# A change to a kernel

A Trainium2 kernel in raw Bass. Each change is traced through the code before it is run; then its result is given, and at the end why.

## The inputs

From the reference program:

~~~python
D_MODEL = 1024
BATCH = 1
SEQ = 512
DEPTH = 2
GRID_W = 64
CTX_LEN = 256
EPS = 1e-6
F_GROUPS = 4
F_GROUP_DIM = D_MODEL // 16
F_WIDTH = F_GROUPS * F_GROUP_DIM
M_HEADS = 4
M_HEAD_DIM = 3 * D_MODEL // 32
M_WIDTH = M_HEADS * M_HEAD_DIM
M_CHUNK = 64
K_CONV = 5
A_HEADS = 4
A_NOPE = 64
A_ROPE = 32
A_V = 3 * D_MODEL // 32
A_WIDTH = A_HEADS * A_V
Q_LORA = D_MODEL // 4
KV_LORA = D_MODEL // 8
Q_BLOCK = 128
ROPE_THETA = 10000.0
MLP_HIDDEN = 4 * D_MODEL
IN_WIDTHS = (F_WIDTH, M_WIDTH, M_WIDTH, M_WIDTH, M_WIDTH, 4 * M_HEADS, Q_LORA, KV_LORA, A_ROPE)
IN_WIDTH = F_WIDTH + 4 * M_WIDTH + 4 * M_HEADS + Q_LORA + KV_LORA + A_ROPE
MIX_WIDTH = F_WIDTH + M_WIDTH + A_WIDTH
HEAD_DIM = 64
A_Q_HEADS = 8
A_KV_HEADS = 2
B_GROUPS = ((128, 1), (512, 4), (2048, 16))
B_HEADS = 4
N_B = len(B_GROUPS)
D_FF = 4 * D_MODEL
A_Q_W = A_Q_HEADS * HEAD_DIM
A_KV_W = A_KV_HEADS * HEAD_DIM
B_W = B_HEADS * HEAD_DIM
IN_W = sum(IN_SIZES)
_drawn_inputs = setup_inputs
def setup_inputs(seed=0):
    out = dict(first_inputs(seed))
    for name, value in second_inputs(seed + 1).items():
        if name != "x":
            out[name + "_2"] = value
    return out
def setup_inputs(seed=0):
    import zlib
    import numpy as np
    out = dict(_drawn_inputs(seed))
    spreads = {}
    factors = {'g_norm1': 8.0,
     'g_norm2': 4.667,
     'g_mlstm': 8.0,
     'g_q_norm': 8.0,
     'g_kv_norm': 8.0,
     'g_final': 3.007,
     'g_mix_2': 4.308,
     'q_norm_a_2': 8.0,
     'k_norm_a_2': 8.0,
     'q_norm_b_2': 8.0,
     'k_norm_b_2': 8.0}
    for name, (base, spread) in spreads.items():
        noise = np.random.default_rng([zlib.crc32(name.encode()), seed]).standard_normal(out[name].shape)
        drawn = base * np.exp(spread * noise) if base else spread * noise
        out[name] = __import__('jax').numpy.asarray(drawn.astype(out[name].dtype))
    for name, factor in factors.items():
        out[name] = (out[name] * factor).astype(out[name].dtype)
    return out
~~~

## The kernel

This version passes the check below. Parts that the changes do not touch are left out, as marked.

~~~python
from contextlib import ExitStack, contextmanager
import concourse.bass as bass
from concourse import mybir
P = 128
D = 1024
KC = D // P
S = 512
C = 256
T_ALL = S + C
NT = S // P
NTC = T_ALL // P
EPS = 1e-6
MH, MD = 4, 96
NOPE, ROPE, AV = 64, 32, 96
FG = 64
HID = 4096
GRP = 512
# ... lines 18 to 22 left out
PB, PG1, PG2, PGQ, PGKV, PBI, PBF, PCONV, PGM = 0, 48, 56, 64, 66, 67, 68, 69, 109
PQA, PKA, PQB = 64, 65, 66
MODT = 24
MASK_COLS = 2 * 448 + 2 * P
MOD_FIRST, MOD_RING = 6, 3
MOD_EARLY, MOD_NORM, MOD_FOLD = 14, 4, 6
ARENA = 15360
N_PHASES = 1 + 2 * 5 + 1 + 2 * 2 + 1
F32 = mybir.dt.float32
F32R = mybir.dt.float32r
ALU = mybir.AluOpType
ACT = mybir.ActivationFunctionType
AX = mybir.AxisListType
class Tally:
# ... lines 37 to 41 left out
        for i, per in self.frames:
# ... lines 43 to 45 left out
    def next(self, key, k=1):
        self.count[key] = self.count.get(key, 0) + k
        return self._value(key)
    def now(self, key, more=0):
        return self._value(key) + more
    @contextmanager
    def loop(self, n, name):
        where = (self.name, *self.path, name)
        per = self.per_pass.get(where, {})
# ... lines 55 to 64 left out
        assert per in ({}, step), where
# ... lines 66 to 70 left out
def program(nc, io, per_pass):
    with ExitStack() as ctx:
# ... lines 73 to 77 left out
        h_hi = sb("h_hi", [P, KC, T_ALL], F32R)
        h_lo = sb("h_lo", [P, KC, T_ALL], F32R)
# ... lines 80 to 86 left out
        ones = sb("ones", [P, P])
        prm = sb("prm", [P, PCOLS])
        cact = sb("cact", [P, 4, KC, 2])
        mod = sb("mod", [P, 48, 2])
        gain = sb("gain", [P, 2, KC, 2])
        gfin = sb("gfin", [P, KC])
        eps = sb("eps", [P, 1])
        small = sb("small", [P, 80])
        mxg = sb("mxg", [P, 32])
        pp = [ctx.enter_context(nc.psum_tensor(f"pair{i}", [P, PAIR_COLS], F32)) for i in range(4)]
        H32, U32 = h_hi[:].bitcast(F32), u_hi[:].bitcast(F32)
# ... lines 98 to 114 left out
        tile_used = sem("tile_used")
        job_act = sem("job_for_act")
        job_dve = sem("job_for_dve")
        pair_free = [sem(f"pair_free{i}") for i in range(4)]
# ... lines 119 to 125 left out
        mod_used = sem("mod_used")
        act_dve = sem("act_dve")
        act_pool = sem("act_pool")
        act_pe = sem("act_pe")
        dve_act = sem("dve_act")
        dve_pe = sem("dve_pe")
# ... lines 132 to 141 left out
        sq_free = sem("square_free")
# ... lines 143 to 154 left out
        x_done = sem("x_chunk_final")
        h_ready = sem("h_chunk_ready")
        gates_in = sem("gates_in_sbuf")
        last_sq = sem("last_square")
        mod_folded = sem("mod_folded")
# ... lines 160 to 184 left out
        fold_ring = [area(4 * T_ALL + i * S, 2, 256) for i in range(MOD_RING)]
        n_sq = [area(i * T_ALL, T_ALL) for i in range(2)]
        n_acc = area(2 * T_ALL, T_ALL)
        n_r = area(3 * T_ALL, T_ALL)
        n_t = [area((4 + i) * T_ALL, T_ALL) for i in range(4)]
# ... lines 190 to 275 left out
        gate = [area(i * KC * S, KC, S) for i in range(2)]
# ... lines 277 to 284 left out
        def bank(b):
            return pp[b // 2][:, (b % 2) * S:(b % 2 + 1) * S]
# ... lines 287 to 309 left out
        def dil_mask(n):
            at, k = ((0, 448), (448, 448), (896, P), (896 + P, P))[n]
            m = d_mask[:, at:at + k].unsqueeze(1)
            return m.to_broadcast([P, 2, k]) if n < 2 else m.unsqueeze(1).to_broadcast([P, 2, NT, P])
# ... lines 314 to 319 stand in the diff
            return v.rearrange("p (a b) -> p a b", b=256)
# ... lines 321 to 344 left out
        def _(sp):
# ... lines 346 to 376 left out
        def _(pe):
# ... lines 378 to 384 left out
            def barrier():
                pe.drain().then_inc(phase, 1)
                pe.wait_ge(phase, t.next(phase, 4))
                pe.sem_inc(phase_seen, 1)
            def take_pair(p):
                pe.wait_ge(pair_free[p], t.next(pair_free[p]))
            def pair_read(p):
                pe.wait_ge(pair_free[p], t.now(pair_free[p], 1))
            def tile():
                slot = t.tile % 2
                t.tile += 1
                pe.wait_ge(w_lo_done, t.next("w_pe") + 2)
                return w_hi[slot], w_lo[slot]
            def passes(w, r):
                return ((w[0], r[0]), (w[0], r[1]), (w[1], r[0]))
            def feature_job(w, kc, rows, c0, m, width, rhs, n, p, signal, k_wait=None):
                take_pair(p)
                for k in range(kc):
                    if k_wait:
                        k_wait(k)
                    for i, (a, b) in enumerate(passes(w, rhs)):
                        for lo, hi in segments(n):
                            mm = pe.matmul(pp[p][0:m, lo:hi], a[0:rows, k * width + c0:k * width + c0 + m],
# ... lines 408 to 413 stand in the diff
                    for c, out in enumerate(outs):
                        for i, (a, b) in enumerate(passes(w, H)):
                            for lo, hi in segments(n):
                                mm = pe.matmul(out[:, lo:hi], a[:, k * 256 + c * P:k * 256 + (c + 1) * P], b[:, k, lo:hi],
                                               start=(k == 0 and i == 0), stop=(k == KC - 1 and i == 2))
                        if k == KC - 1:
                            mm.then_inc(signals[c], 1)
# ... lines 421 to 426 left out
            U, H = (u_hi, u_lo), (h_hi, h_lo)
# ... lines 428 to 435 left out
            def folded_products(tiles, i, s, sums, vectors):
                for c in range(2):
                    for v in range(vectors):
                        out = pp[3][:, bass.ds(i * (4 * tiles) + (S + s * 4 + c * 2 + v), 3 - vectors)]
                        mm = pe.matmul(out, sums[:, v, c * P:(c + 1) * P], ones[:, 0:3 - vectors], start=True, stop=True)
                return mm
            def first_mod():
                pe.wait_ge(dve_pe, t.next(dve_pe))
                rows = (pp[0], pp[1], pp[0], pp[2])
                def folded(f):
                    pe.wait_ge(fold_done, f + 1)
                    for c in range(2):
                        for v in range(2):
                            at = S + (MODT - MOD_FOLD + f) * 4 + c * 2 + v
# ... lines 450 to 468 left out
            def turn(g, rows, blocks):
                pe.wait_ge(rows_in, t.next(rows_in))
                for c in range(blocks):
                    at = S + 16 * g + 2 * c
                    mm = pe.transpose(pp[3][:, at:at + 2], rows[:, c * P:(c + 1) * P], ident[0:2, 0:2])
                mm.then_inc(rows_turned, 1)
            def norm(n):
                barrier()
                pe.wait_ge(dve_pe, t.next(dve_pe))
                plain_job(0, [(pp[0][:, a:b], ones[:], n_acc[:, a:b], True, False) for a, b in segments(n)], None)
                pe.wait_ge(last_sq, t.next(last_sq))
                for a, b in segments(n):
                    mm = pe.matmul(pp[0][:, a:b], ones[:], n_sq[1][:, a:b], start=False, stop=True)
                mm.then_inc(job_act, 1)
            def norm_mod():
                take_pair(3)
                for ti in range(14, 18):
                    out = pp[2][0:2, ti % 4 * 256:(ti % 4 + 1) * 256] if ti < 16 else \
                        pp[3][0:2, (ti - 16) * 256:(ti - 15) * 256]
                    mod_row(ti, (2, 3, 4, 2)[ti - 14], out)
            def h_wait(k):
                pe.wait_ge(h_ready, t.next(h_ready))
# ... lines 491 to 501 left out
            def first_down(w, n):
                def part(c, ks):
# ... lines 504 to 511 left out
                for c in range(2):
                    take_pair(c + 1)
# ... lines 514 to 526 stand in the diff
                for half in range(2):
# ... lines 528 to 550 stand in the diff
                    turn(3, rows_first, 8)
                    turn(4, rows_last, 4)
# ... lines 553 to 639 left out
            def mla(n):
# ... lines 641 to 741 left out
                mm.then_inc(job_act, 1)
# ... lines 743 to 748 left out
                def part(c, heads):
# ... lines 750 to 757 left out
                for c in range(3):
                    take_pair(c)
                    part(c, range(3))
                pe.wait_ge(mla_y, t.next(mla_y))
                for c in range(3):
# ... lines 763 to 771 stand in the diff
                    if k_wait:
                        k_wait(k)
                    for i, (a, b) in enumerate(passes(w, H)):
# ... lines 775 to 777 left out
            def bank_rope(slot, sq, qg):
                pair_read(slot)
                take_pair(2)
# ... lines 781 to 789 stand in the diff
                    for k in ks:
                        for n, (a, b) in enumerate(passes(w, H)):
                            mm = pe.matmul(bank(1), a[:, k * 256 + P:(k + 1) * 256], b[:, k, 0:S],
                                           start=(k == 0 and n == 0), stop=(k == KC - 1 and n == 2))
                    return mm
                def turned():
# ... lines 796 to 798 left out
                    mm.then_inc(job_act, 1)
# ... lines 800 to 825 left out
                def outputs(s):
# ... lines 827 to 830 left out
                    for kv in range(2):
                        mm = pe.matmul(bank(4 + 2 * (j % 2) + kv), g_va[kv][:, c, :], g_p[s % 3][:, kv, :],
                                       start=(c == 0), stop=(c == NT - 1))
# ... lines 834 to 840 stand in the diff
                bank_product(w, 0, 256, 0, job_act)
                bank_rope(1, g_sq[1], g_qg[1])
                bank_product(w, P, 256, 1, tile_used)
                bank_rope(0, g_sq[0], g_qg[0])
                t.next(rope_done)
                early, late = range(2), range(2, NT)
# ... lines 847 to 854 left out
                by_feature(w, range(4, KC)).then_inc(tile_used, 1)
# ... lines 856 to 860 left out
                pe.wait_ge(max_done, t.now(max_done, 2))
# ... lines 862 to 874 left out
            def dilated():
# ... lines 876 to 882 left out
                def scores(n, b, by_key):
# ... lines 884 to 888 left out
                    first = True
# ... lines 890 to 1014 left out
            def gates():
# ... lines 1016 to 1021 left out
                pe.wait_ge(dve_pe, t.next(dve_pe))
                for _ in range(4):
                    w = tile()
                    for c in range(2):
# ... lines 1026 to 1031 left out
                                                   stop=(k == ks[-1] and i == 2))
                        mm.then_inc(tile_used if c else job_dve, 1)
# ... lines 1034 to 1062 stand in the diff
        def _(act):
            t = Tally(act, "act", per_pass)
            for p in range(4):
                act.sem_inc(pair_free[p], 1)
            act.sem_inc(st_probs, 2)
            def barrier():
                act.drain().then_inc(phase, 1)
                act.wait_ge(phase, t.next(phase, 4))
                act.sem_inc(phase_seen, 1)
            def finish(ins, *signals):
                ins.then_inc(own_act, 1)
                act.wait_ge(own_act, t.next(own_act))
                for s in signals:
                    act.sem_inc(s, 1)
            def split():
                slot = t.tile % 2
                t.tile += 1
                act.wait_ge(raw_in[slot], t.next(raw_in[slot], 16))
                act.wait_ge(tile_used, t.next("split"))
                act.activation(w_hi[slot][:], raw[slot][:], ACT.Copy).then_inc(w_hi_done, 1)
            def job(last=False):
                if last:
                    act.wait_ge(tile_used, t.now("split", 1))
                else:
                    act.wait_ge(job_act, t.next(job_act))
# ... lines 1088 to 1097 left out
            def first_mod():
# ... lines 1099 to 1106 left out
                def rows(g, p):
# ... lines 1108 to 1125 left out
            def late_rows():
                act.wait_ge(mod_used, MOD_FIRST + 18)
# ... lines 1128 to 1130 left out
                finish(act.activation(rows_last, pp[3][0:2, 0:S], ACT.Copy), pair_free[3], rows_in)
            def square(j, n):
# ... lines 1133 to 1145 stand in the diff
                    return
                finish(act.activation(n_r[:, 0:n], pp[0][:, 0:n], ACT.Ln, bias=eps[:, 0:1], scale=1.0 / D), pair_free[0])
                act.activation(n_r[:, 0:n], n_r[:, 0:n], ACT.Exp, scale=-0.5).then_inc(act_dve, 1)
                for j in range(KC):
                    act.wait_ge(dve_act, t.next(dve_act))
                    for s, (a, b) in enumerate(segments(n)):
                        ins = act.activation(h_hi[:, j, a:b], n_t[j % 4][:, a:b], ACT.Identity,
                                             bias=mod[:, 24 * which + j, s:s + 1])
                    ins.then_inc(act_dve, 1)
            def mlp(n, layer):
                def load_ring(i, s):
                    act.wait_ge(mod_folded, t.next(mod_folded))
                    load_mod(layer + 1, mod_ring, i, s)
                def group(i, last):
# ... lines 1160 to 1162 left out
                    for half in range(2):
                        split()
                        for c in range(2):
# ... lines 1166 to 1169 left out
                            act.activation(u_hi[:, 2 * half + c, 0:n], m_r[c][:, 0:n], ACT.Square).then_inc(hid_hi, 1)
                    for half in range(2):
                        split()
                        if half:
# ... lines 1174 to 1180 stand in the diff
                    act.dma_start(prm[:], io["prm"][layer + 1]).then_inc(const_in["prm"], 16)
                    for s in range(MOD_RING):
# ... lines 1183 to 1187 left out
            def fourier_constants():
                act.dma_start(arena[:, 8 * T_ALL:8 * T_ALL + F_CONST], io["fconst"]).then_inc(const_in["fourier"], 16)
            def fourier(n):
# ... lines 1191 to 1194 left out
                for c in range(2):
                    job()
                    act.activation(u_hi[:, c, 0:n], pp[c][:, 0:n], ACT.Copy).then_inc(act_dve, 1)
# ... lines 1198 to 1286 left out
                            act.wait_ge(tile_used, t.now("split", 2 if h + 1 < MH else 1))
# ... lines 1288 to 1296 left out
            def mla(n, layer):
# ... lines 1298 to 1334 left out
                def sums(h):
                    act.wait_ge(mla_used, t.now("mla_base") + NTC * (h + 1) + 3)
                    for i in range(3):
                        ins = act.activation(a_sum[32 * i:32 * i + 32, 0:n], pp[2 + h % 2][96:128, 0:n], ACT.Copy)
                    ins.then_inc(act_dve, 1)
                def high(h):
                    act.wait_ge(dve_act, t.next(dve_act))
                    act.activation(u_hi[0:96, h, 0:n], a_y[:, 0:n], ACT.Copy).then_inc(act_dve, 1)
# ... lines 1343 to 1359 left out
                for s in range(MH * NTC):
# ... lines 1361 to 1366 left out
                    if c == 0 and h:
                        sums(h - 1)
                    if c == 4 and h:
                        high(h - 1)
# ... lines 1371 to 1380 stand in the diff
                act.activation(sq, bank(slot), ACT.Square).then_inc(pair_free[slot], 1)
# ... lines 1382 to 1384 left out
            def gqa():
                act.dma_start(arena[:, 0:B0], io["brope"][0]).then_inc(const_in["gqa"], 16)
                act.activation(g_sel, ident[:], ACT.Copy)
                def scaled(i, slot, last):
                    job(last=last)
                    rope_scaled(slot, PKA if i == 0 else PQA, g_qg[i % 2], g_sq[i % 2])
                def by_feature():
                    job(last=True)
                    act.activation(g_vt, bank(1), ACT.Copy).then_inc(pair_free[1], 1)
# ... lines 1394 to 1417 left out
                def sums(j):
                    act.wait_ge(st_used, t.now("st_base") + 4 * (j + 1) + 3)
                    act.activation(g_sum[0:64, :], bank(4 + 2 * (j % 2))[64:128, :], ACT.Copy)
                    act.activation(g_sum[64:128, :], bank(5 + 2 * (j % 2))[0:64, :], ACT.Copy).then_inc(act_dve, 1)
                def high(j):
                    act.wait_ge(dve_act, t.next(dve_act))
                    act.activation(u6_hi[:, j, :], g_y[j % 2], ACT.Copy).then_inc(act_dve, 1)
# ... lines 1425 to 1437 left out
            def dilated():
# ... lines 1439 to 1471 left out
                def sums():
                    act.wait_ge(dl_used, t.next(dl_used, 4) + 3)
                    act.activation(d_sum[0:64], halves(bank(6)[64:128, :]), ACT.Copy)
                    act.activation(d_sum[64:128], halves(bank(7)[0:64, :]), ACT.Copy).then_inc(act_dve, 1)
                def high(pr):
                    act.activation(halves(u6_hi[:, 4 + pr, :]), d_y[pr], ACT.Copy).then_inc(act_dve, 1)
# ... lines 1478 to 1523 left out
                act.wait_ge(dve_act, t.next(dve_act))
                high(1)
            def gates():
# ... lines 1527 to 1537 left out
                for i in range(4):
                    split()
                    for c in range(2):
                        act.wait_ge(dve_act, t.next(dve_act))
# ... lines 1542 to 1549 stand in the diff
            act.dma_start(gfin[:], io["gfin"]).then_inc(const_in["start"], 16)
            barrier()
            first_mod()
# ... lines 1553 to 1573 stand in the diff
        def _(dve):
            t = Tally(dve, "dve", per_pass)
            dve.sem_inc(w_lo_done, 2)
            dve.sem_inc(sq_free, 2)
            dve.sem_inc(decay_free, 2)
            dve.sem_inc(num_free, 1)
            dve.sem_inc(rope_done, 2)
            dve.sem_inc(max_done, 2)
            dve.sem_inc(st_free, 2)
            dve.sem_inc(dl_unit_free, 1)
            dve.sem_inc(dl_out_free, 1)
            dve.sem_inc(mod_folded, MOD_RING)
            def barrier():
                dve.drain().then_inc(phase, 1)
                dve.wait_ge(phase, t.next(phase, 4))
                dve.sem_inc(phase_seen, 1)
            def finish(ins, *signals):
                ins.then_inc(own_dve, 1)
                dve.wait_ge(own_dve, t.next(own_dve))
                for s in signals:
                    dve.sem_inc(s, 1)
            def split():
                slot = t.tile % 2
                t.tile += 1
                t.next("split")
                dve.wait_ge(w_hi_done, t.next(w_hi_done))
                dve.tensor_tensor(w_lo[slot][:], raw[slot][:], w_hi[slot][:].bitcast(F32), ALU.subtract)\
                   .then_inc(w_lo_done, 1)
            def job(last=False):
                if last:
                    dve.wait_ge(tile_used, t.now("split", 1))
                else:
                    dve.wait_ge(job_dve, t.next(job_dve))
            def heard(k=1):
                dve.wait_ge(act_dve, t.next(act_dve, k))
            def residual(j, n, p, which, squares=False):
# ... lines 1610 to 1620 left out
            def add_square(j, n):
# ... lines 1622 to 1649 left out
            def first_mod():
# ... lines 1651 to 1660 left out
                dve.sem_inc(x_done, KC)
# ... lines 1662 to 1676 left out
            def set_half(which, col):
                at = 24 * which
                finish(dve.tensor_tensor(mod[:, at:at + 24, :],
                                         pp[3][:, S + 48 * which:S + 48 * which + 48].rearrange("p (a b) -> p a b", b=2),
# ... lines 1681 to 1691 stand in the diff
                        add_square(j, n)
                barrier()
                heard()
# ... lines 1695 to 1699 left out
                def scaled(j):
                    if j >= 4:
                        dve.wait_ge(h_ready, t.now(h_ready) - (KC - j + 3))
                    for s, (a, b) in enumerate(segments(n)):
                        ins = dve.scalar_tensor_tensor(n_t[j % 4][:, a:b], x[:, j, a:b], gain[:, which, j, s:s + 1],
                                                       n_r[:, a:b], ALU.mult, ALU.mult)
                    ins.then_inc(dve_act, 1)
                def low(j):
                    heard()
                    for s, (a, b) in enumerate(segments(n)):
                        ins = dve.scalar_tensor_tensor(h_lo[:, j, a:b], n_t[j % 4][:, a:b],
                                                       mod[:, 24 * which + j, s:s + 1], H32[:, j, a:b],
                                                       ALU.add, ALU.subtract)
                    ins.then_inc(h_ready, 1)
# ... lines 1714 to 1720 left out
            def mlp(n, layer):
                def ring_fold(s):
                    if layer < 3:
                        dve.wait_ge(mod_used, t.next(mod_used) + MOD_FIRST - MOD_RING)
                        fold(layer + 1, s, mod_ring[s], fold_ring[s], 2 if layer == 0 else 1, mod_folded)
                def group(last):
                    for half in range(2):
# ... lines 1728 to 1751 stand in the diff
                    dve.wait_ge(rows_turned, 5)
                    dve.wait_ge(fold_used, MOD_FOLD)
                    set_half(1, PG2)
# ... lines 1755 to 1882 left out
            def mla(n):
# ... lines 1884 to 1961 left out
                for h in range(MH):
                    heard()
                    finish(dve.reciprocal(a_sum[:, 0:n], a_sum[:, 0:n]))
                    finish(dve.tensor_tensor(a_y[:, 0:n], pp[2 + h % 2][0:96, 0:n], a_sum[:, 0:n], ALU.mult),
# ... lines 1966 to 1978 stand in the diff
                dve.wait_ge(pool_dve, t.next(pool_dve))
                finish(dve.tensor_tensor(tm, tm, qc, ALU.add))
                heard()
# ... lines 1982 to 1984 left out
            def gqa():
# ... lines 1986 to 1999 left out
                early, late = range(2), range(2, NT)
# ... lines 2001 to 2054 left out
                def scaled(pr):
                    heard()
                    finish(dve.reciprocal(d_sum, d_sum))
                    dve.tensor_tensor(d_y[pr][0:64], halves(bank(6)[0:64, :]), d_sum[0:64], ALU.mult)
                    finish(dve.tensor_tensor(d_y[pr][64:128], halves(bank(7)[64:128, :]), d_sum[64:128], ALU.mult),
                           dl_out_free, *([dve_act] if pr else []))
                def low(pr):
                    heard()
                    finish(dve.tensor_tensor(halves(u6_lo[:, 4 + pr, :]), d_y[pr], halves(U632[:, 4 + pr, :]), ALU.subtract),
                           *([dve_pe] if pr else []))
# ... lines 2065 to 2104 left out
            def gates():
# ... lines 2106 to 2109 left out
                for i in range(4):
                    split()
                    for c in range(2):
# ... lines 2113 to 2115 left out
                        dve.tensor_tensor(a, pp[c][:, 0:S], gate[0][:, j, :], ALU.mult)
                        finish(dve.tensor_tensor(b, pp[c][:, S:2 * S], gate[1][:, j, :], ALU.mult), pair_free[c])
# ... lines 2118 to 2147 stand in the diff
        def _(pool):
            t = Tally(pool, "pool", per_pass)
            pool.sem_inc(hid_full, 2)
            pool.sem_inc(hid_lo, 2)
            def barrier():
                pool.drain().then_inc(phase, 1)
                pool.wait_ge(phase, t.next(phase, 4))
                pool.sem_inc(phase_seen, 1)
            def norm(n):
                barrier()
# ... lines 2158 to 2201 left out
            def rope_cos(part, qg, qc):
                for i in part:
                    pool.wait_ge(act_pool, t.next(act_pool))
                    pool.wait_ge(rope_done, t.next(rope_done))
                    pool.tensor_tensor(qc[i % 2], qg[i % 2], b_cos, ALU.mult).then_inc(pool_dve, 1)
            pool.memset(ones[:], 1.0)
            pool.memset(eps[:], EPS)
# ... lines 2209 to 2222 stand in the diff
                rope_cos(range(5), g_qg, g_qc)
                pool.wait_ge(const_in["dilated"], t.next("dilated", 16))
                rope_cos(range(2), r_qg, r_qc)
# ... lines 2226 to 2232 stand in the diff
    import numpy as np
    k = w.shape[0] // rows
# ... lines 2235 to 2350 left out
        for half in range(2):
# ... lines 2352 to 2376 left out
        first = l < 2
# ... lines 2378 to 2411 left out
def build(nc, arrays, per_pass):
    io = {k: nc.dram_tensor(f"in_{k}_dram", v.shape, F32, kind="ExternalInput").ap() for k, v in arrays.items()}
    io["rows"] = nc.dram_tensor("negm_rows_dram", (36, T_ALL), F32, kind="Internal").ap()
    io["out"] = nc.dram_tensor("out_dram", _OUT, F32, kind="ExternalOutput").ap()
# ... lines 2416 to 2428 left out
~~~

## The check

Each version is built for the chip and then run in the instruction-level simulator with its race detector on. The run must end, and the outputs must be finite and agree with the reference within bounds. A version can fail by a data race, a semaphore race, a deadlock, NaN or inf, wrong values, a read of memory that it has not written, or a refusal by the build. The simulator fills memory that was never written with NaN and refuses most reads of bytes that still belong to an earlier tile. The race detector takes semaphore waits and drains, with what follows from them, as order. Queue order serves between TensorE's matmuls and transposes, except in the row-tile case below; on another engine it does not order a compute instruction's write after an earlier compute instruction's read, whatever the distance. It also counts as data races, when nothing orders them, two engines on one PSUM bank and 32-partition quadrant, reads included; two matmuls from different row tiles of one tiling mode into one bank and quadrant; and two Pool instructions in which different Q7 cores both read or both write the same 16 partitions, the cores being counted from each operand's start partition. A wait on an engine's compute instruction covers its earlier compute instructions. Most reads of SBUF or PSUM bytes last written under another tensor's name are refused, padding included.

## Change 1, to the kernel above

~~~diff
--- before.py
+++ after.py
@@ -314,6 +314,12 @@
         def dil_scores(b, n):
             v = dil_unit(b)
             return v[:, :, 0:448] if n < 2 else v.rearrange("p a (c b) -> p a c b", b=P)
+        def parts_of(n):
+            return [(0, S // 2), (S // 2, S)] if n == S else [(0, S), (S, n)]
+        def tail_pair(f, q):
+            return q if f == 6 else 3 if q == 7 else (2 + q) % 3
+        def late_at(f):
+            return {6: 0, 7: 3} if f == 6 else {4: -1, 5: 0, 6: 1, 7: 3}
         def residue(v):
             return v.rearrange("p (u r) -> p r u", r=NT)
         def halves(v):
@@ -408,6 +414,45 @@
                                            b[0:rows, k, lo:hi], start=(k == 0 and i == 0),
                                            stop=(k == kc - 1 and i == 2))
                 mm.then_inc(signal, 1)
+            def sums(n, part):
+                a, b = parts_of(n)[part]
+                pe.wait_ge(dve_pe, t.next(dve_pe))
+                take_pair(3)
+                pe.matmul(pp[3][:, 0:b - a], ones[:], n_acc[:, a:b], start=True, stop=False)
+                pe.wait_ge(last_sq, t.next(last_sq))
+                pe.matmul(pp[3][:, 0:b - a], ones[:], n_sq[1][:, a:b], start=False, stop=True).then_inc(job_act, 1)
+            def tail_jobs(w, f, kc, rows, width, rhs, n, folds=None):
+                per = KC - f
+                for q in range(2 * per):
+                    a, b = parts_of(n)[q // per]
+                    c, p = q % per, tail_pair(f, q)
+                    take_pair(p)
+                    for k in range(kc):
+                        if q == per and k == kc // 2 and f == 6:
+                            sums(n, 0)
+                        for i, (x_, y_) in enumerate(passes(w, rhs)):
+                            mm = pe.matmul(pp[p][:, 0:b - a], x_[0:rows, k * width + c * P:k * width + (c + 1) * P],
+                                           y_[0:rows, k, a:b], start=(k == 0 and i == 0), stop=(k == kc - 1 and i == 2))
+                    mm.then_inc(tile_used if q == 2 * per - 1 else job_dve, 1)
+                    if q == 1 and folds:
+                        folds()
+                    if q == per and f == 4:
+                        sums(n, 0)
+            def halved_first_jobs(w, outs, n, norm_n, signals):
+                for part, (a, b) in enumerate(parts_of(norm_n)):
+                    if a >= n:
+                        t.next(h_ready, KC)
+                        continue
+                    for k in range(KC):
+                        if part == 0 and k == 6:
+                            sums(norm_n, 1)
+                        h_wait(k)
+                        for c, out in enumerate(outs):
+                            for i, (x_, y_) in enumerate(passes(w, H)):
+                                mm = pe.matmul(out[:, a:b], x_[:, k * 256 + c * P:k * 256 + (c + 1) * P], y_[:, k, a:b],
+                                               start=(k == 0 and i == 0), stop=(k == KC - 1 and i == 2))
+                            if k == KC - 1 and b == n:
+                                mm.then_inc(signals[c], 1)
             def first_jobs(w, outs, n, signals):
                 for k in range(KC):
                     h_wait(k)
@@ -514,13 +559,17 @@
                     part(c, range(3))
                 for c in range(2):
                     part(c, (3,)).then_inc(job_dve, 1)
-            def mlp_group(n, layer, i, first_group):
+            def mlp_group(n, layer, i, first_group, last=False):
+                def folds():
+                    for s in range(MOD_RING):
+                        pe.wait_ge(mod_folded, t.next(mod_folded) + MOD_RING)
+                        folded_products(MOD_RING, i, s, fold_ring[s], 2 if layer == 0 else 1).then_inc(mod_used, 1)
                 for half in range(2):
                     w = tile()
                     if first_group and half == 0:
                         take_pair(0)
                         take_pair(1)
-                        first_jobs(w, (pp[0], pp[1]), n, (job_act, tile_used))
+                        halved_first_jobs(w, (pp[0], pp[1]), n, n, (job_act, tile_used))
                         continue
                     for c in range(2):
                         feature_job(w, KC, P, c * P, P, 256, H, n, (2 * half + c) % 3, tile_used if c else job_act)
@@ -528,23 +577,29 @@
                     w = tile()
                     if half == 0:
                         first_down(w, n)
+                    elif last and layer in (0, 2):
+                        tail_jobs(w, 4, 4, P, 512, U, n, folds)
+                        return
                     for c in range(2 if half == 0 else 0, 4):
+                        if half and last and c == 2 and layer < 3:
+                            folds()
                         feature_job(w, 4, P, c * P, P, 512, U, n, (4 * half + c + 1) % 3,
                                     tile_used if c == 3 else job_dve)
-                if layer < 3:
-                    for s in range(MOD_RING):
-                        pe.wait_ge(mod_folded, t.next(mod_folded) + MOD_RING)
-                        folded_products(MOD_RING, i, s, fold_ring[s], 2 if layer == 0 else 1).then_inc(mod_used, 1)
+                if layer < 3 and not last:
+                    folds()
             def mlp(n, layer):
                 mlp_group(n, layer, 0, True)
                 with t.loop(HID // GRP - 2, f"mlp{layer}") as i:
                     mlp_group(n, layer, i + 1, False)
-                mlp_group(n, layer, HID // GRP - 1, False)
+                mlp_group(n, layer, HID // GRP - 1, False, True)
             def fourier(n):
                 w = tile()
                 take_pair(0)
                 take_pair(1)
-                first_jobs(w, (pp[0], pp[1]), n, (job_act, tile_used))
+                if n == S:
+                    halved_first_jobs(w, (pp[0], pp[1]), n, T_ALL, (job_act, tile_used))
+                else:
+                    first_jobs(w, (pp[0], pp[1]), n, (job_act, tile_used))
                 pair_read(0)
                 pair_read(1)
                 if n > S:
@@ -763,9 +818,7 @@
                     part(c, (3,)).then_inc(job_dve, 1)
                 take_pair(3)
                 part(3, range(MH)).then_inc(tile_used, 1)
-                w = tile()
-                for c in range(4):
-                    feature_job(w, MH, 96, c * P, P, 512, U, n, c, tile_used if c == 3 else job_dve)
+                tail_jobs(tile(), 4, MH, 96, 512, U, n)
             def bank_product(w, c0, width, slot, signal, k_wait=None):
                 take_pair(slot)
                 for k in range(KC):
@@ -781,9 +834,7 @@
                 pe.matmul(bank(2), b_blk, sq, start=True, stop=True).then_inc(job_act, 1)
                 take_pair(3)
                 pe.matmul(bank(3), b_perm, qg, start=True, stop=True).then_inc(job_dve, 1)
-            def gqa():
-                for p in range(4):
-                    pair_read(p)
+            def gqa(layer):
                 def by_feature(w, ks):
                     if 0 in ks:
                         take_pair(1)
@@ -834,7 +885,12 @@
                     mm.then_inc(st_used, 1)
                 take_pair(0)
                 take_pair(1)
-                first_jobs(tile(), (bank(0), bank(1)), S, (job_act, tile_used))
+                if layer == 3:
+                    halved_first_jobs(tile(), (bank(0), bank(1)), S, S, (job_act, tile_used))
+                else:
+                    first_jobs(tile(), (bank(0), bank(1)), S, (job_act, tile_used))
+                for p in range(2, 4):
+                    pair_read(p)
                 pe.wait_ge(const_in["gqa"], t.next("gqa", 16))
                 bank_rope(0, g_sq[0], g_qg[0])
                 w = tile()
@@ -1034,29 +1090,27 @@
                 take_pair(2)
                 take_pair(3)
                 first_jobs(tile(), (pp[2], pp[3]), S, (job_dve, tile_used))
-                for i in range(1, 4):
+                for i in range(1, 3):
                     w = tile()
                     for c in range(2):
                         feature_job(w, KC, P, c * P, P, 256, H, S, (2 * i + c + 2) % 4, tile_used if c else job_dve)
+                tail_jobs(tile(), 6, KC, P, 256, H, S)
             barrier()
             first_mod()
+            norm(T_ALL)
+            norm_mod()
             for layer in range(2):
                 n = T_ALL if layer == 0 else S
-                norm(T_ALL)
-                if layer == 0:
-                    norm_mod()
                 fourier(n)
                 mlstm(n)
                 mla(n)
-                norm(n)
                 mlp(n, layer)
             norm(S)
+            norm(S)
             for layer in range(2, 4):
-                norm(S)
-                gqa()
+                gqa(layer)
                 dilated()
                 gates()
-                norm(S)
                 mlp(S, layer)
             barrier()
         @block.scalar
@@ -1133,13 +1187,43 @@
                 act.wait_ge(x_done, t.next(x_done))
                 act.wait_ge(sq_free, t.next(sq_free))
                 act.activation(n_sq[j % 2][:, 0:n], x[:, j, 0:n], ACT.Square).then_inc(act_dve if j < KC - 1 else last_sq, 1)
-            def norm(n, which=None, fresh=False, early=None):
+            def part_square(j, e, a, b):
+                act.wait_ge(x_done, t.next(x_done))
+                act.wait_ge(sq_free, t.next(sq_free))
+                act.activation(n_sq[e % 2][:, a:b], x[:, j, a:b], ACT.Square).then_inc(act_dve if j < KC - 1 else last_sq, 1)
+            def halved_norm(n, f, which, early=None):
+                late = late_at(f)
+                def high(j, a, b, s):
+                    act.wait_ge(dve_act, t.next(dve_act))
+                    act.activation(h_hi[:, j, a:b], n_t[j % 4][:, a:b], ACT.Identity,
+                                   bias=mod[:, 24 * which + j, s:s + 1]).then_inc(act_dve, 1)
+                for part, (a, b) in enumerate(parts_of(n)):
+                    s = part if n > S else 0
+                    def late_squares(at):
+                        if part:
+                            return
+                        for j in range(f, KC):
+                            if late[j] == at:
+                                part_square(j, j + KC - f, *parts_of(n)[1])
+                    if part == 0:
+                        for j in range(f, KC):
+                            part_square(j, j, a, b)
+                    late_squares(-1)
+                    job()
+                    finish(act.activation(n_r[:, a:b], pp[3][:, 0:b - a], ACT.Ln, bias=eps[:, 0:1], scale=1.0 / D),
+                           pair_free[3])
+                    act.activation(n_r[:, a:b], n_r[:, a:b], ACT.Exp, scale=-0.5).then_inc(act_dve, 1)
+                    if part == 0 and early:
+                        early()
+                    for j in range(KC):
+                        high(j, a, b, s)
+                        if j:
+                            late_squares(j - 1)
+            def norm(n, which=None, fresh=False):
                 if fresh:
                     for j in range(KC):
                         square(j, n)
                 barrier()
-                if early:
-                    early()
                 job()
                 if which is None:
                     rsqrt_mean(n_r[:, 0:n], pp[0][:, 0:n], D, 0)
@@ -1174,7 +1258,7 @@
                             load(0)
                             load(1)
                             load(2)
-                        if last and layer < 3:
+                        if last and layer < 3 and (half == 0 or layer == 1):
                             for c in range(4):
                                 square(4 * half + c, n)
                 if layer < 3:
@@ -1371,10 +1455,10 @@
                 sums(MH - 1)
                 high(MH - 1)
                 t.next("mla_base", MH * NTC)
-                for i in range(2):
-                    split()
-                    for c in range(4):
-                        square(4 * i + c, n)
+                split()
+                for c in range(4):
+                    square(c, n)
+                split()
             def rope_scaled(slot, col, qg, sq):
                 act.wait_ge(rope_done, t.next(rope_done))
                 act.activation(qg, bank(slot), ACT.Copy, scale=prm[:, col:col + 1]).then_inc(act_pool, 1)
@@ -1542,8 +1626,9 @@
                         act.activation(h_hi[:, 2 * i + c, 0:S], mx_f[2 * c], ACT.Copy).then_inc(act_dve, 1)
                 for i in range(4):
                     split()
-                    square(2 * i, S)
-                    square(2 * i + 1, S)
+                    if i < 3:
+                        square(2 * i, S)
+                        square(2 * i + 1, S)
             exp_table()
             act.dma_start(small[:, 0:64], io["cv"]).then_inc(const_in["start"], 16)
             act.dma_start(ident[:], io["ident"]).then_inc(const_in["start"], 16)
@@ -1553,21 +1638,26 @@
             split()
             for layer in range(2):
                 n = T_ALL if layer == 0 else S
-                norm(T_ALL, 0, early=fourier_constants if layer else None)
                 if layer == 0:
+                    norm(T_ALL, 0)
                     late_rows()
+                else:
+                    halved_norm(T_ALL, 4, 0, early=fourier_constants)
                 fourier(n)
                 mlstm(n)
                 mla(n, layer)
-                norm(n, 1)
+                halved_norm(n, 4, 1)
                 mlp(n, layer)
             norm(S)
             for layer in range(2, 4):
-                norm(S, 0, fresh=layer == 2)
+                if layer == 2:
+                    norm(S, 0, fresh=True)
+                else:
+                    halved_norm(S, 4, 0)
                 gqa()
                 dilated()
                 gates()
-                norm(S, 1)
+                halved_norm(S, 6, 1)
                 mlp(S, layer)
             barrier()
         @block.vector
@@ -1681,11 +1771,72 @@
                                          prm[:, PB + at:PB + at + 24].unsqueeze(2).to_broadcast([P, 24, 2]), ALU.add))
                 dve.scalar_tensor_tensor(gain[:, which], mod[:, at + 8:at + 16, :], 1.0,
                                          prm[:, col:col + 8].unsqueeze(2).to_broadcast([P, 8, 2]), ALU.add, ALU.mult)
-            def set_mod():
+            def set_first_half():
                 dve.wait_ge(const_in["prm"], t.next("prm", 16))
-                dve.wait_ge(mod_used, t.now(mod_used) + MOD_FIRST)
                 set_half(0, PG1)
-                set_half(1, PG2)
+            def halved_norm(n, f, which, gate, modulated=False):
+                late = late_at(f)
+                first = t.now(h_ready)
+                def part_residual(j, part):
+                    a, b = parts_of(n)[part]
+                    s, p = part if n > S else 0, tail_pair(f, part * (KC - f) + j - f)
+                    job(last=part == 1 and j == KC - 1)
+                    finish(dve.scalar_tensor_tensor(x[:, j, a:b], pp[p][:, 0:b - a], mod[:, 16 + 24 * gate + j, s:s + 1],
+                                                    x[:, j, a:b], ALU.mult, ALU.add), pair_free[p], x_done)
+                def part_add(j, part):
+                    a, b = parts_of(n)[part]
+                    heard()
+                    finish(dve.tensor_tensor(n_acc[:, a:b], n_acc[:, a:b], n_sq[(j + part * (KC - f)) % 2][:, a:b], ALU.add),
+                           sq_free, *([dve_pe] if j == KC - 2 else []))
+                def scaled(j, part):
+                    a, b = parts_of(n)[part]
+                    s = part if n > S else 0
+                    if j >= 4:
+                        dve.wait_ge(h_ready, first + KC * part + j - 3)
+                    dve.scalar_tensor_tensor(n_t[j % 4][:, a:b], x[:, j, a:b], gain[:, which, j, s:s + 1],
+                                             n_r[:, a:b], ALU.mult, ALU.mult).then_inc(dve_act, 1)
+                def low(j, part):
+                    a, b = parts_of(n)[part]
+                    s = part if n > S else 0
+                    heard()
+                    dve.scalar_tensor_tensor(h_lo[:, j, a:b], n_t[j % 4][:, a:b], mod[:, 24 * which + j, s:s + 1],
+                                             H32[:, j, a:b], ALU.add, ALU.subtract).then_inc(h_ready, 1)
+                def late_residuals(at):
+                    for j in range(f, KC):
+                        if late[j] == at:
+                            part_residual(j, 1)
+                            if j == KC - 1:
+                                dve.sem_inc(sq_free, 1)
+                                if modulated:
+                                    set_half(1, PG2)
+                def late_adds(at):
+                    for j in range(f, KC - 1):
+                        if late[j] == at:
+                            part_add(j, 1)
+                for j in range(f, KC):
+                    part_residual(j, 0)
+                    if j == f:
+                        add_square(f - 1, n)
+                    else:
+                        part_add(j - 1, 0)
+                dve.sem_inc(sq_free, 1)
+                late_residuals(-1)
+                late_adds(-1)
+                if modulated:
+                    dve.wait_ge(mod_used, t.now(mod_used) + MOD_FIRST)
+                for part in range(2):
+                    heard()
+                    scaled(0, part)
+                    scaled(1, part)
+                    for j in range(KC):
+                        low(j, part)
+                        if j + 2 < KC:
+                            scaled(j + 2, part)
+                        if part == 0:
+                            if j:
+                                late_adds(j - 1)
+                            late_residuals(j)
+                t.next(h_ready, 2 * KC)
             def norm(n, which=None, fresh=False):
                 if fresh:
                     for j in range(KC):
@@ -1728,24 +1879,31 @@
                         split()
                         for c in range(2):
                             if half and c == 0:
-                                ring_fold(0)
+                                ring_fold(1 if last else 0)
                             dve.wait_ge(hid_hi, t.next(hid_hi))
                             dve.wait_ge(hid_full, t.next(hid_full) + 2)
                             dve.tensor_tensor(u_lo[:, 2 * half + c, 0:n], m_f[c][:, 0:n], U32[:, 2 * half + c, 0:n],
                                               ALU.subtract).then_inc(hid_lo, 1)
+                            if last and half == 0 and c:
+                                ring_fold(0)
                     for half in range(2):
                         split()
+                        if half and last and layer in (0, 2):
+                            return
                         for c in range(4):
                             job(last=c == 3)
                             residual(4 * half + c, n, (4 * half + c + 1) % 3, 1, last and layer < 3)
-                            if c == 1:
-                                ring_fold(1 + half)
+                            if c == 1 and (half == 0 or not last):
+                                ring_fold(2 if last else 1 + half)
+                                if last and layer < 3:
+                                    set_first_half()
                 group(False)
                 with t.loop(HID // GRP - 2, f"mlp{layer}"):
                     group(False)
                 group(True)
-                if layer < 3:
-                    set_mod()
+                if layer == 1:
+                    dve.wait_ge(mod_used, t.now(mod_used) + MOD_FIRST)
+                    set_half(1, PG2)
             def fourier(n):
                 split()
                 if n > S:
@@ -1966,13 +2124,11 @@
                            pair_free[2 + h % 2], dve_act)
                     heard()
                     finish(dve.tensor_tensor(u_lo[0:96, h, 0:n], a_y[:, 0:n], U32[0:96, h, 0:n], ALU.subtract), mla_y)
-                j = 0
-                for _ in range(2):
-                    split()
-                    for c in range(4):
-                        job(last=c == 3)
-                        residual(j, n, c, 0, True)
-                        j += 1
+                split()
+                for c in range(4):
+                    job(last=c == 3)
+                    residual(c, n, c, 0, True)
+                split()
             def bank_rope(tm, qc, root, hi, lo, source, back):
                 job()
                 finish(dve.tensor_tensor(tm, bank(3), b_sin, ALU.mult), pair_free[3])
@@ -2118,30 +2274,37 @@
                         finish(dve.tensor_tensor(a, a, b, ALU.add), dve_act)
                         heard()
                         dve.tensor_tensor(h_lo[:, j, 0:S], a, H32[:, j, 0:S], ALU.subtract).then_inc(h_ready, 1)
-                for i in range(4):
+                for i in range(3):
                     split()
                     for c in range(2):
                         job(last=c == 1)
                         residual(2 * i + c, S, (2 * i + c + 2) % 4, 0, squares=True)
+                split()
             dve.wait_ge(const_in["start"], 48)
             barrier()
             first_mod()
             split()
             for layer in range(2):
                 n = T_ALL if layer == 0 else S
-                norm(T_ALL, 0)
+                if layer == 0:
+                    norm(T_ALL, 0)
+                else:
+                    halved_norm(T_ALL, 4, 0, 1, modulated=True)
                 fourier(n)
                 mlstm(n)
                 mla(n)
-                norm(n, 1)
+                halved_norm(n, 4, 1, 0)
                 mlp(n, layer)
             norm(S)
             for layer in range(2, 4):
-                norm(S, 0, fresh=layer == 2)
+                if layer == 2:
+                    norm(S, 0, fresh=True)
+                else:
+                    halved_norm(S, 4, 0, 1, modulated=True)
                 gqa()
                 dilated()
                 gates()
-                norm(S, 1)
+                halved_norm(S, 6, 1, 0)
                 mlp(S, layer)
             barrier()
         @block.gpsimd
@@ -2209,14 +2372,15 @@
             barrier()
             for layer in range(2):
                 n = T_ALL if layer == 0 else S
-                norm(T_ALL)
+                if layer == 0:
+                    norm(T_ALL)
                 mlstm(n)
                 mla()
-                norm(n)
                 mlp(n, layer)
             barrier()
             for layer in range(2, 4):
-                norm(S)
+                if layer == 2:
+                    norm(S)
                 pool.wait_ge(const_in["gqa"], t.next("gqa", 16))
                 pool.memset(g_va[0][:, :, 64:128], 1.0)
                 pool.memset(g_va[1][:, :, 0:64], 1.0)
@@ -2226,7 +2390,6 @@
                 pool.wait_ge(st_free, t.next(st_free, 4) + 2)
                 pool.memset(d_v[:, :, :, 64:128], 1.0)
                 rope_cos(range(2, 12), r_qg, r_qc)
-                norm(S)
                 mlp(S, layer)
             barrier()
 def _w_tile(w, cols=None, rows=P):
~~~

### Trace

1. Hunks in diff order.
- Helpers `parts_of`, `tail_pair` and `late_at` are added.
- PE gains `sums` (pp[3][:, 0:b-a]; waits `dve_pe`, `pair_free[3]`, `last_sq`; raises `job_act`), `tail_jobs` and `halved_first_jobs` (`h_ready` twice KC).
- PE `mlp_group`: tail jobs in layers 0 and 2, and `folds` moved. `fourier`, `mla`, `gqa(layer)` and `gates` use the halved forms.
- PE main: one `norm(T_ALL)` before layer 0, two `norm(S)` in the middle, the rest removed.
- ACT: `part_square`, `halved_norm`, fewer `square` calls.
- DVE: `set_first_half`, `halved_norm`, `ring_fold` order changed, residuals cut at the tail.
- Pool: `norm` removed at the same places.
- No hunk touches `N_PHASES` or the SP block.

2. Tile prefetch. Does `w = tile()` in `fourier` block before `sums(norm_n, 1)`, starving `halved_norm`? ACT and DVE both issue `split()` once before the layer loop, so splits run one tile ahead. The last mlp group still calls `split()` for half 1 before `return`, `mla` keeps its second `split()`, and `gates` keeps the fourth. The next phase's tile is therefore split before `halved_norm`. No cycle there.

3. Pairs with f=4. PE takes q=0..7 on pairs 2,0,1,2,0,1,2,3, with `sums(n, 0)` on pair 3 after q=4. DVE uses `tail_pair(f, part * (KC - f) + j - f)`, giving the same list. q=7 takes pair 3 after ACT's `finish(... Ln ...), pair_free[3])`. `sums(…, 1)` takes it after the residual of j=7 at `late[7] = 3`. With f=6 the pairs are 0,1,2,3, and `sums` comes before q=3. Counts agree.

4. `act_dve` order, f=4. ACT gives part-0 squares 4,5,6, then part-1 square 4, the Exp, high0, high1, square5, high2, square6, high3. DVE hears adds 4,5,6, part-1 add 4, n_r, low0, low1, add5, low2, add6, low3. These match. For f=6, high0, high1, square6 matches low0, low1, add6. Square 7 signals `last_sq` and is issued after high4. PE reaches it at k=6 after `h_wait(5)`, and low(5) needs nothing from that sum.

5. Square slots. Part-1 squares have e=8..11, so n_sq[0],[1],[0],[1]. DVE adds `n_sq[(j + part * (KC - f)) % 2]`, the same slots. Square e=9 uses the credit of the bare `dve.sem_inc(sq_free, 1)`, which itself does not wait for PE's read of n_sq[1]. It writes the other column range, so the bytes are disjoint. The second credit restores two for the next norm.

6. PSUM groups. `sums` writes pair 3's first bank; `folded_products` writes from column S, its second. In `halved_first_jobs` both halves of n=512 share a bank, but part 0 ends at k=7 before part 1's `start`. The Trainium skill's PSUM page says the start flag clears bits over the bank, not data, so the first half keeps its sums.

7. Does `set_first_half` read pp[3]'s second bank while PE runs the last `folds()`? DVE does residual c=1, `ring_fold(2)`, then `set_half(0, PG1)` with `finish`, then residual c=2, which frees pair 0. PE calls `folds()` after q=1, which takes pair 0 (or, in layer 1, after c=1, also pair 0). The read is ordered first. Later, `set_half(1, PG2)` follows `wait_ge(mod_used, ...)`, and PE cannot pass the part-0 wait for k=5 before it.

8. Arena. fold_ring spans 3072..4608 and n_t[0], n_t[1] the same columns. `if modulated: dve.wait_ge(mod_used, ...)` stands before `scaled(0, part)`, so PE has finished reading. n_acc parts are disjoint: PE reads 0..b of part 0 while DVE adds part 1.

9. H in gates. `tail_jobs(tile(), 6, ...)` reads H columns 256..512 in q=2,3 while ACT and DVE rewrite columns 0..256. Columns 0..256 were last read by q=1, before the part-0 sum. Part 1 is rewritten only after `sums(n, 1)`, behind q=3.

10. h_ready totals. DVE's wait `first + KC * part + j - 3` covers low(j-4). It counts 2·KC at the end. PE takes 2·KC as well, through the `t.next(h_ready, KC)` skip when a >= n. DVE's later fourier output follows part 1 in its queue, which puts the unseen context reads behind it.

11. Barriers. Each barrier adds 4 to `phase` and 4 to `phase_seen`. Before: one at the start, two norms in each of layers 0 and 1 plus those inside left-out bodies, one middle `norm(S)`, two norms in each of layers 2 and 3, one final. The constant is `N_PHASES = 1 + 2 * 5 + 1 + 2 * 2 + 1` = 17. Its terms fit the printed calls if `mlstm` and `mla` hold three per layer. The term `2 * 2` is exactly the two norms of layers 2 and 3.

12. After, removed on PE, ACT, DVE and Pool alike: layer 0's second norm, both of layer 1, layer 2's second, both of layer 3. That is six, so every engine passes 11 barriers if the hidden three per layer stand. The four engines agree with each other: initial, norm(T_ALL), hidden ones, middle two (Pool's `barrier()` plus its layer-2 `norm(S)`), final. So `phase` itself does not hang.

13. Who uses `phase_seen` and `N_PHASES`? No printed line waits on `phase_seen`, yet all four engines raise it after every barrier. SP takes no part in `t.next(phase, 4)`. A user of the constant, likely a reader of `phase_seen`, must lie in left-out lines, and none is changed. If that wait asks for 4·17 = 68 on a count that only the barriers raise, only 44 increments now arrive and it never passes. The use cannot be read, so this stays an inference from the constant's fit to the old call list.

14. Pool without barriers. In layer 3 its `memset(g_va...)` waits for `const_in["gqa"]`, whose DMA ACT issues after its `halved_norm`, so the mlp's accesses are behind it. The tail of low(7) against it stood under the same wait in the old norm; the area's columns are left out.

15. Weighing. The halved pipeline closes in pairs, banks, signals and columns. The remaining suspicion is the unchanged count of 17 phases against 11 raised, a permanent wait on every schedule if the hidden reader compares with it. The forecast is a hang at the end of the run, with moderate certainty; otherwise a pass, the riskiest access then being DVE's read of pp[3]'s second bank, closed by pair 0.

Verdict before the run: it deadlocks (chance of passing: 47 in 100).

### Result

The version deadlocked.

~~~text
DeadlockException: Deadlock detected!
simulate(): machine quiescent with 5 timeline(s) still parked — deadlock:
  The program has branches, so an instruction said to be still to come may never run.
  Core 0: SP is stuck at I-120 (DMACopy, kernel.py:380): phase_done (Sem111) is 44 and must be >= 68. Everything found on this core that adds to it has run; DVE I-22701 (Drain, just after kernel.py:1701) is the last in program order.
  Core 0: PL is stuck at I-23421 (EventSemaphore): barrier_Pool_Activation_PE_DVE_SP_gather (Sem96) is 3 and must be >= 4. SP I-23418 (Drain, just after kernel.py:380) would add 1, but comes 2 instructions after I-120, where SP is stuck.
  Core 0: PE is stuck at I-23415 (EventSemaphore): barrier_Pool_Activation_PE_DVE_SP_release (Sem97) is 0 and must be >= 1. PL I-23422 (EventSemaphore) would add 4, but comes 1 instruction after I-23421, where PL is stuck.
  Core 0: ACT is stuck at I-23413 (EventSemaphore): barrier_Pool_Activation_PE_DVE_SP_release (Sem97) is 0 and must be >= 1. PL I-23422 (EventSemaphore) would add 4, but comes 1 instruction after I-23421, where PL is stuck.
  Core 0: DVE is stuck at I-23417 (EventSemaphore): barrier_Pool_Activation_PE_DVE_SP_release (Sem97) is 0 and must be >= 1. PL I-23422 (EventSemaphore) would add 4, but comes 1 instruction after I-23421, where PL is stuck.
~~~

## Trying a fix

Step 13 found it. SP's DMACopy I-120 waits for `phase_done` >= 68, likely 4 times the 17 of `N_PHASES`; the barriers gave 44, four engines times 11. The repair must make the constant 11: restoring six barriers would undo the change.

~~~diff
--- before.py
+++ after.py
@@ -28,5 +28,5 @@
 MOD_EARLY, MOD_NORM, MOD_FOLD = 14, 4, 6
 ARENA = 15360
-N_PHASES = 1 + 2 * 5 + 1 + 2 * 2 + 1
+N_PHASES = 1 + 1 + 2 * 3 + 2 + 1
 F32 = mybir.dt.float32
 F32R = mybir.dt.float32r
~~~

With the constant at 11, a wait of 4 times it asks for 44, which is what arrives, still only after the final barrier of all four engines. The sum counts the start, layer 0's norm, three per layer left in the first two layers, two middle norms and the end. The compute engines ran out their programs, so no further hang is likely. Wrong values or a race that the deadlock hid remain the risk. Chance of passing: 77 in 100.

The patched version passed the check.

The pass confirms that a total of 11 lets the program end with agreeing outputs and no race reported; the patched version was not run on a chip. The patch cures the fault, adds no order and gives up nothing of the change. Its split of six hidden barriers as "three per layer" is a guess at left-out lines: only the sum is confirmed. The line in which SP waits is left out too, so that it takes its total from `N_PHASES` rests on the message's 68 and on this pass.

## Why change 1 failed

The deciding rule comes from the message and the code's counts: a wait for more than the total of all increments never ends, in any schedule. Before the change the barriers of the four engines supplied exactly the total that the constant stood for, and that equality protected SP's wait. A chip would hang too, as the Trainium skill's page on debugging hangs lists unsatisfiable semaphore waits as a cause.

The trace in hindsight. Steps 11 to 13 decided it, and their counts hold. Two points rested on left-out lines: the barriers inside the hidden bodies, and the wait on the phase count with its factor of four. Step 13 supposed that this wait reads `phase_seen`. The message names a Drain as the last instruction that adds to `phase_done`, and in the printed `barrier()` the drain raises `phase`, which points to a wait of SP on `phase`. Step 12's "So `phase` itself does not hang" then holds for the four engines' own waits but not for SP's. What the barriers give is the same either way, since each barrier adds 4 to both. The message's totals bear out six hidden barriers in all and that factor, but not how the six divide among the bodies. Recounted, the pair order, the `act_dve` order, the square slots 8 to 11 and the ring's 3072 to 4608 stand. The pass of the patched version, with only the constant changed, shows that the check finds no other fault in the halved norm. The overlap left open in step 14, low(7) against Pool's memset, was not flagged there; the area's columns remain unseen.

To carry over. When a change removes or adds barriers or norms on every engine, recount the increments that all the barriers then give and compare the sum with any hand-written total, here `N_PHASES`, that another engine may wait on. Agreement among the engines that still meet does not cover an engine outside the barrier.
